# Four-layer transformer trunk: three attention mixers, convolved gated feed-forward, split-precision weights

A Trainium2 kernel in raw Bass, and a series of changes to it. Each change is traced through the code, then its result is given.

The kernel runs four layers over 256 tokens, with weights streamed as units of two halves. Each half lands in one of four w_raw slots; ScalarE rounds it into w_hi (hi_ready) and VectorE subtracts to make w_lo (lo_ready), so the tensor engine can build near-fp32 products from float32r parts. In the feed-forward, each of 22 up_unit turns joins two matmul halves in both_c, applies a three-tap convolution on ScalarE and VectorE, then Silu, a GpSimd product and a new hi/lo split. All engines run their own instruction streams, and only counted semaphores order them. Most counts are formulas in the unit or turn number, so each increment must stand for exactly one half, head or item.

## The inputs

The reference program's inputs, by name, type and shape:

~~~text
x: float32 [1, 256, 1024]
p: float32 [4, 1, 256, 256]
attn_norm: float32 [4, 1024]
w_in_a: float32 [2, 1024, 3088]
b_f: float32 [2, 16]
qn_a: float32 [2, 64]
kn_a: float32 [2, 64]
w_in_b: float32 [1, 1024, 3072]
rel_bias: float32 [1, 257, 16]
qn_b: float32 [1, 64]
kn_b: float32 [1, 64]
w_in_c: float32 [1, 1024, 1280]
sinks: float32 [1, 16]
qn_c: float32 [1, 64]
kn_c: float32 [1, 64]
w_o: float32 [4, 1024, 1024]
ffn_norm: float32 [4, 1024]
w_up: float32 [4, 1024, 5632]
conv_w: float32 [4, 3, 5632]
conv_b: float32 [4, 5632]
w_down: float32 [4, 2816, 1024]
ple_norm: float32 [4, 1024]
w_ple_gate: float32 [4, 1024, 1024]
w_ple_proj: float32 [4, 256, 1024]
~~~

## The kernel

This version passes the check below. Parts that the changes do not touch are left out, as marked.

~~~python
from contextlib import ExitStack
import concourse.bass as bass
from concourse import mybir
import numpy as np
F32 = mybir.dt.float32
F32R = mybir.dt.float32r
ALU = mybir.AluOpType
ACT = mybir.ActivationFunctionType
AX = mybir.AxisListType
P = 128
D = 1024
SEQ = 256
DEPTH = 4
TT = SEQ // P
KC = D // P
HEADS = 16
HD = 64
D_FF = 2816
FC = D_FF // P
PLE = 256
EPS = 1e-6
CHUNK = 64
BIG = 1.0e30
FOX, REL, SWA = 0, 1, 2
MIXER = [i % 3 for i in range(DEPTH)]
UNIT = 2048
HALF = UNIT // 2
RING = 4
RAW = 4
IN_UNITS = {FOX: 12, REL: 12, SWA: 5}
ROW_UNITS = 4
DOWN_UNITS = FC // 2
DOWN_TAIL = 3
FIRST_IN, FIRST_O, FIRST_PLE, FIRST_UP, FIRST_DOWN, FIRST_GATE = [], [], [], [], [], []
# ... lines 35 to 43 left out
UNITS = _u
BLOCKS = {
# ... lines 46 to 49 left out
SEQUENCE = {m: [(0, 0), (1, 0), (0, 1), (1, 1)] + [(i, t) for i in range(2, len(b)) for t in range(TT)]
            for m, b in BLOCKS.items()}
FIRST_BLOCK = [sum(len(BLOCKS[m]) for m in MIXER[:i]) for i in range(DEPTH)]
ITEMS = {m: [s for s in SEQUENCE[m] if b[s[0]][0] != "v"] for m, b in BLOCKS.items()}
VS = {m: [s for s in SEQUENCE[m] if "v" in b[s[0]][0]] for m, b in BLOCKS.items()}
FIRST_ITEM = [sum(len(ITEMS[m]) for m in MIXER[:i]) for i in range(DEPTH)]
FIRST_V = [sum(len(VS[m]) for m in MIXER[:i]) for i in range(DEPTH)]
C_MASKF, C_MASKW, C_MASKB, C_SEL, C_COS, C_SIN, C_END = np.cumsum([0, SEQ, SEQ, 64, HEADS, 64, 128]).tolist()
S_GAIN, S_SINK, S_END = np.cumsum([0, DEPTH * 2 * HD, HEADS]).tolist()
CUM_LO = 32
PAIRS = HEADS // 2
LAG = {FOX: 1, REL: 1, SWA: 2}
EARLY_PIECES = {FOX: 8, REL: 8, SWA: 3}
STEP_PIECES = {FOX: {0: (8, 9), 1: (10, 11), 2: (12,), 3: (13,), 4: (14,), 5: (15,)}, SWA: {0: (3,)}}
STEP_PIECES[REL] = STEP_PIECES[FOX]
ITEMS_AFTER_PIECE = {FOX: {1: (2,), 3: (3,), 6: (4,), 7: (5,)}, SWA: {0: (2,), 1: (3,)}}
ITEMS_AFTER_PIECE[REL] = ITEMS_AFTER_PIECE[FOX]
STEP_ITEMS = {FOX: {1: (6, 7)}, REL: {1: (6, 7)}, SWA: {2: (4,), 3: (5,)}}
RSTD_ORDER = {FOX: range(8), REL: range(8), SWA: (0, 2, 1, 3, 4, 5)}
STEP_O = {FOX: {6: ((0, 0),), 7: ((1, 0),), 8: ((0, 1), (1, 1))},
          SWA: {6: ((0, 0),), 8: ((1, 0), (0, 1)), 9: ((1, 1),), 10: ((2, 0),)}}
STEP_O[REL] = STEP_O[FOX]
O_TAIL = {FOX: ((2, 0), (2, 1), (3, 0), (3, 1)), SWA: ((2, 1), (3, 0), (3, 1))}
O_TAIL[REL] = O_TAIL[FOX]
BEFORE_STEP_V = {FOX: {2: (1,)}, REL: {2: (1,)}, SWA: {}}
STEP_V = {FOX: {1: (0,), 4: (2,), 5: (3,)}, SWA: {}}
STEP_V[REL] = STEP_V[FOX]
STEP_SPLITS = {FOX: {1: (16,), 2: (17, 18), 3: (19,), 4: (20,), 5: (21,), 6: (22,), 7: (23,)},
               SWA: {1: (8,), 2: (9,)}}
STEP_SPLITS[REL] = STEP_SPLITS[FOX]
LAST_UNIT = [u for L in range(DEPTH) for u in (FIRST_PLE[L] - 1, FIRST_GATE[L] - 1, FIRST_GATE[L] + ROW_UNITS - 1)]
def last_block(m):
    return len(BLOCKS[m]) - 1
def item_heads(m, block):
    return 2 if BLOCKS[m][block][0] == "kv" else 8
def pieces(m):
    return [(i, g, t) for i in range(2, len(BLOCKS[m])) for g in range(BLOCKS[m][i][2]) for t in range(TT)]
class Chain:
    def __init__(self, engine, sem):
        self.engine, self.sem, self.n = engine, sem, 0
    def inc(self, ins):
        ins.then_inc(self.sem, 1)
        self.n += 1
    def wait(self):
        self.engine.wait_ge(self.sem, self.n)
def over_units(engine, first, count, body, peel=False):
    turns = count // RING
    def call(j, i):
        u = first + j
        half = lambda q: ((2 * u + q) % RAW, (2 * u + q) // RAW + 1 + (0 if i is None else i * (2 * RING // RAW)))
        body(u if i is None else i * RING + u, u % RING, half, j if i is None else i * RING + j)
    for j in range(RING if peel else 0):
        call(j, None)
    with engine.Fori(int(peel), turns) as i:
        for j in range(RING):
            call(j, i)
    for j in range(turns * RING, count):
        call(j, None)
def half_of(u):
    return lambda q: ((2 * u + q) % RAW, (2 * u + q) // RAW + 1)
def trunk(nc, weights, x_in, p_in, gains, smalls, gainT_in, bf_in, conv, wf_in, rel_in, ident_in, consts_in, out):
    with ExitStack() as ctx:
        sb = lambda name, shape, dt=F32, c=ctx: c.enter_context(nc.sbuf_tensor(name, shape, dt))
        sem = lambda name: ctx.enter_context(nc.semaphore(name))
# ... lines 114 to 126 left out
        ctx.enter_context(nc.sbuf_tensor("pad", [P, 8], F32))
# ... lines 128 to 175 left out
        SC = {FOX: 4, REL: 4, SWA: 6}
# ... lines 177 to 179 left out
        def sc(m, h):
            slot = h % SC[m]
            return sc_tok[:, slot, :] if slot < 4 else sc_gain[:, slot - 4, :]
        psum = ctx.enter_context(nc.psum_tensor("bank", [P, 8, 512], F32))
# ... lines 184 to 193 left out
        def in_bank(i, t):
            return acc[2 * t + i] if i < 2 else acc[2 + t] if i == 3 else acc[t]
        def item_bank(m, i):
            if m == SWA and i >= 4:
                return acc[i - 4]
            return aux[i - 2] if 2 <= i < 4 else aux[2 + i % 2]
        def rstd_count(L, i):
            return FIRST_ITEM[L] + RSTD_ORDER[MIXER[L]].index(i) + 1
        def value_bank(pair):
            return aux[2 + pair % 2]
        def pt_bank(h):
            return acc[2 + h % 2]
        def up_banks(L, slot):
            b = 4 + 2 * ((slot - FIRST_UP[L]) % 2)
            return psum[:, b:b + 2, :]
        o_banks = [acc[0], acc[1], aux[0], aux[1]]
        ple_banks = [aux[2], aux[3], acc[2], acc[3]]
        def row_bank(n, t, b):
            return (o_banks if n % 3 == 1 else acc)[2 * t + b]
# ... lines 213 to 293 left out
        def wait_tile(engine, update, t, b):
            if b == 0:
                engine.wait_ge(half_done, 2 * update + t + 1)
            elif t == 0:
                engine.wait_ge(tile_done, update + 1)
            else:
                engine.wait_ge(unit_used, LAST_UNIT[update] + 1)
        def wait_block(engine, L, i, t):
            if t == 0:
                engine.wait_ge(in_done, FIRST_BLOCK[L] + i + 1)
            else:
                engine.wait_ge(unit_used, FIRST_IN[L] + sum(b[2] for b in BLOCKS[MIXER[L]][:i + 1]))
        def group(L, name):
            return {"o": range(FIRST_O[L], FIRST_O[L] + ROW_UNITS),
                    "down": range(FIRST_GATE[L] - DOWN_TAIL, FIRST_GATE[L]),
                    "gate": range(FIRST_GATE[L], FIRST_GATE[L] + ROW_UNITS)}[name]
        def item_cols(m, n):
            return item_heads(m, ITEMS[m][n][0]) * HD
        def item_place(m, n):
            kind, c, _ = BLOCKS[m][ITEMS[m][n][0]]
            return ((qT_hi, qT_lo) if kind == "q" else (kT_hi, kT_lo)) + (4 * c, 2 if kind == "kv" else 4)
        def item_gain(L, i):
            which = 0 if BLOCKS[MIXER[L]][ITEMS[MIXER[L]][i][0]][0] == "q" else 1
            return gainT[:, L, which:which + 1]
# ... lines 318 to 343 left out
        def _(act):
            own = Chain(act, act_own)
            def split_hi(u, slot, half, first=False, halves=(0, 1)):
                for q in halves:
                    raw, loads = half(q)
                    act.wait_ge(raw_landed[raw], loads * 16)
                    if not first and q == halves[0]:
                        act.wait_ge(unit_used, u - (RING - 1))
                    nc.scalar.activation(w_hi[:, slot, q * HALF:(q + 1) * HALF], w_raw[:, raw, :], ACT.Copy).then_inc(hi_ready, 1)
            def split_next(u):
                if u + RING < UNITS:
                    split_hi(u + RING, u % RING, half_of(u + RING))
            def split_half(first, j):
                u = first + j // 2 + RING
                split_hi(u, u % RING, half_of(u), halves=(j % 2,))
            def later(half):
                return lambda q: (half(q)[0], half(q)[1] + 2 * RING // RAW)
            def split_looped(u, slot, half, k):
                split_hi(u + RING, slot, later(half))
            def square(n, t):
# ... lines 364 to 372 left out
            def round_hT(n, t):
                for b in range(2):
                    act.wait_ge(tr_done, 4 * n + 2 * t + b + 1)
                    nc.scalar.activation(hT_hi[:, 4 * b:4 * b + 4, t * P:(t + 1) * P],
                                         row_bank(n, t, b)[:, :].rearrange("p (c s) -> p c s", c=4),
                                         ACT.Copy).then_inc(hT_hi_ready, 1)
            def sigmoids(L, t):
                for b in range(2):
                    wait_tile(act, 3 * L + 2, t, b)
                    nc.scalar.activation(tok[:, t, b * 512:(b + 1) * 512], acc[2 * t + b][:, :],
                                         ACT.Sigmoid).then_inc(sg_ready, 1)
            def norm(n, units, before=None, between=None):
                units = list(units)
                if before:
                    before(0)
                    split_half(units[0], 0)
                    square(n, 0)
                    split_half(units[0], 1)
                    split_next(units[1])
                else:
                    square(n, 0)
                    for u in units[:-2]:
                        split_next(u)
                round_hT(n, 0)
                if before:
                    before(1)
                if units[:-2]:
                    split_next(units[-2])
                square(n, 1)
                if between:
                    split_next(units[-1])
                    between()
                    round_hT(n, 1)
                else:
                    split_next(units[-1])
                    round_hT(n, 1)
# ... lines 409 to 416 left out
            act.wait_ge(small_landed, 80)
            nc.scalar.activation(wf_hi[:], wf_raw[:], ACT.Copy).then_inc(wf_hi_ready, 1)
            nc.scalar.activation(nsink[:], sink, ACT.Copy, scale=-1.0).then_inc(sink_ready, 1)
            act.wait_ge(consts_landed, 16)
            nc.scalar.activation(sel[:], sel_raw, ACT.Copy).then_inc(sel_ready, 1)
            for L in range(DEPTH):
                m = MIXER[L]
                item0, v0 = FIRST_ITEM[L], FIRST_V[L]
                act.wait_ge(p_landed, 16 * (L + 1))
                nc.scalar.activation(p_hi[:], p_raw[:], ACT.Copy).then_inc(ps_hi, 1)
                def copy_items(*items):
                    for i in items:
# ... lines 429 to 432 left out
                        nc.scalar.activation(hi[:, c:c + k, t * P:(t + 1) * P],
                                             item_bank(m, i)[:, 0:k * P].rearrange("p (c s) -> p c s", c=k),
                                             ACT.Copy, scale=1.0 if m == SWA else item_gain(L, i)).then_inc(qkT_hi_ready, 1)
                def evacuate_item(i):
                    blk, t = ITEMS[m][i]
# ... lines 438 to 440 left out
                    if n >= 3:
                        act.wait_ge(qk_tr, n - 2)
                    nc.scalar.activation(qn[:, n % 3, 0:cols], src[:, 0:cols], ACT.Copy).then_inc(raw_ready, 1)
                    if n:
                        act.wait_ge(hsum_ready, n)
# ... lines 446 to 452 left out
                def evacuate_v(j):
                    blk, t = VS[m][j]
                    c = BLOCKS[m][blk][1]
                    wait_block(act, L, blk, t)
                    nc.scalar.activation(v_hi[:, t, c * 512:(c + 1) * 512], in_bank(blk, t)[:, :], ACT.Copy).then_inc(v_hi_ready, 1)
                def gate_logs():
                    act.wait_ge(f_z, L // 3 + 1)
                    own.inc(nc.scalar.activation(fe[:], fz[:], ACT.Abs))
                    own.wait()
                    own.inc(nc.scalar.activation(fe[:], fe[:], ACT.Exp, scale=-1.0))
                    own.wait()
                    nc.scalar.activation(fe[:], fe[:], ACT.Ln, bias=1.0).then_inc(f_ln, 1)
                def round_cum():
                    act.wait_ge(cum_sum, L // 3 + 1)
                    act.wait_ge(cum_zero, 1)
                    nc.scalar.activation(cum[HD:HD + HEADS, :], fz[:], ACT.Copy)
                    nc.scalar.activation(cum[0:HEADS, :], fz[:], ACT.Copy).then_inc(cum_hi_ready, 1)
                if L == 0:
                    act.wait_ge(gainT_ready, 3)
# ... lines 472 to 506 left out
                def exps(h):
                    g = HEADS * L + h
                    for qb in range(2):
# ... lines 510 to 514 left out
                        nc.scalar.activation(sc(m, h)[:, c0:c1], sc(m, h)[:, c0:c1], ACT.Exp,
                                             bias=nmax[:, qb, h:h + 1], scale=qr[:, qb, h:h + 1] if m == SWA else -1.0,
                                             accum_out=den[:, qb, h:h + 1]).then_inc(p_ready, 1)
                def sink_exps(pair):
                    act.wait_ge(esum_ready, pair + 1)
                    hs = slice(2 * pair, 2 * pair + 2)
                    nc.scalar.activation(esink[:, :, hs], esink[:, :, hs], ACT.Exp).then_inc(esink_ready, 1)
                def round_pT(h):
                    g = HEADS * L + h
                    pair = h // 2
                    act.wait_ge(pt_done, g + 1)
                    if PAIRS * L + pair >= 2:
                        act.wait_ge(pv_done, PAIRS * L + pair - 1)
                    nc.scalar.activation(pT_hi[:, pair % 2, h % 2, :], pt_bank(h)[:, 0:3 * P], ACT.Copy).then_inc(pt_hi_ready, 1)
                def round_o(pair):
                    act.wait_ge(pv_done, PAIRS * L + pair + 1)
                    if m != SWA:
                        act.wait_ge(unit_used, FIRST_IN[L] + (11 if pair < 4 else 12))
# ... lines 533 to 558 left out
                    if m != SWA and LAG[m] <= s < PAIRS + LAG[m]:
                        round_pT(2 * (s - LAG[m]))
                        round_pT(2 * (s - LAG[m]) + 1)
                    copy_items(*STEP_ITEMS[m].get(s, ()))
                    for j in STEP_SPLITS[m].get(s, ()):
                        split_half(first, j)
                    if s == PAIRS + 1:
                        split_next(FIRST_O[L])
                n1 = 3 * L + 1
                split_next(FIRST_O[L] + 1)
                split_next(FIRST_O[L] + 2)
                square(n1, 0)
                square(n1, 1)
                act.wait_ge(ple_first, L + 1)
                for b in range(2):
                    nc.scalar.activation(pp[:, 0, b * 512:(b + 1) * 512], ple_banks[b][:, :], ACT.Copy).then_inc(pp_first, 1)
                round_hT(n1, 0)
                split_half(FIRST_O[L] + 3, 0)
                round_hT(n1, 1)
                split_half(FIRST_O[L] + 3, 1)
                split_next(FIRST_PLE[L])
                def silu(b, count):
                    act.wait_ge(conv_done, count)
                    nc.scalar.activation(gate_c[:, b, :], gate_c[:, b, :], ACT.Silu).then_inc(silu_done, 1)
                def round_g(b, count, k):
                    act.wait_ge(prod_done, count)
                    nc.scalar.activation(gT_hi[:, k, :], gate_c[:, b, :], ACT.Copy).then_inc(gT_hi_ready, 1)
                def up_unit(u, slot, half, k):
                    b = slot % 2
                    act.wait_ge(unit_used, u + 1)
                    if not isinstance(k, int) or FC * L + k >= 1:
                        act.wait_ge(up_sum, k + FC * L)
                    nc.scalar.activation(cross_c[:], up_banks(L, slot)[:, :, SEQ:2 * SEQ], ACT.Copy).then_inc(cross_out, 1)
                    if not isinstance(k, int) or k:
                        silu(1 - b, k + FC * L)
                    act.wait_ge(up_sum, k + (FC * L + 1))
                    c = conv_sb[:, L, k, :]
                    if not isinstance(k, int) or FC * L + k >= 2:
                        act.wait_ge(gT_ready, k + (FC * L - 1))
                    nc.scalar.activation(gate_c[:, b, :], both_c[:, 0, :], ACT.Identity,
                                         bias=c[:, 3:4], scale=c[:, 2:3]).then_inc(conv_first, 1)
                    nc.scalar.activation(up_c[:, b, :], both_c[:, 1, :], ACT.Identity,
                                         bias=c[:, 7:8], scale=c[:, 6:7]).then_inc(conv_first, 1)
                    split_hi(u + RING, slot, later(half), halves=(0,))
                    if not isinstance(k, int) or k:
                        round_g(1 - b, k + FC * L, k + -1)
                    split_hi(u + RING, slot, later(half), halves=(1,))
                act.preload_act_table(ACT.Silu)
                over_units(act, FIRST_UP[L], FC, up_unit, peel=True)
                silu((FIRST_UP[L] + FC - 1) % RING % 2, FC * (L + 1))
                round_g((FIRST_UP[L] + FC - 1) % RING % 2, FC * (L + 1), FC - 1)
                over_units(act, FIRST_DOWN[L], DOWN_UNITS - DOWN_TAIL, split_looped)
                norm(3 * L + 2, group(L, "down"))
                act.preload_act_table(ACT.Sigmoid)
                if L + 1 < DEPTH:
                    norm(3 * L + 3, group(L, "gate"), before=lambda t: sigmoids(L, t))
                else:
                    sigmoids(L, 0)
                    sigmoids(L, 1)
        @block.vector
        def _(dve):
            own = Chain(dve, dve_own)
            def split_lo(u, slot, half, halves=(0, 1)):
                for q in halves:
                    dve.wait_ge(hi_ready, u * 2 + (q + 1))
                    cols = slice(q * HALF, (q + 1) * HALF)
                    nc.vector.tensor_tensor(w_lo[:, slot, cols], w_raw[:, half(q)[0], :], w_hi[:, slot, cols].bitcast(F32),
                                            ALU.subtract).then_inc(lo_ready, 1)
            def split_next(u):
                if u + RING < UNITS:
                    split_lo(u + RING, u % RING, half_of(u + RING))
            def split_half(first, j):
                u = first + j // 2 + RING
                split_lo(u, u % RING, half_of(u), halves=(j % 2,))
            def split_looped(u, slot, half, k):
                split_lo(u + RING, slot, half)
            def add_tile(n, t):
                for b in range(2):
                    c = slice(b * 512, (b + 1) * 512)
                    wait_tile(dve, n - 1, t, b)
                    nc.vector.tensor_tensor(x[:, t, c], x[:, t, c], row_bank(n, t, b)[:, :], ALU.add).then_inc(x_ready, 1)
            def add_gated(L, t):
                for b in range(2):
# ... lines 642 to 646 left out
                    own.inc(nc.vector.tensor_tensor(tok[:, t, c], tok[:, t, c], pp[:, t, c], ALU.mult))
                    own.wait()
                    nc.vector.tensor_tensor(x[:, t, c], x[:, t, c], tok[:, t, c], ALU.add).then_inc(x_ready, 1)
            def normalise(n, t):
                dve.wait_ge(rstd_ready, 2 * n + t + 1)
# ... lines 652 to 659 left out
            def rest_hT(n, t):
                for b in range(2):
                    dve.wait_ge(hT_hi_ready, 4 * n + 2 * t + b + 1)
                    part = (slice(None), slice(4 * b, 4 * b + 4), slice(t * P, (t + 1) * P))
                    nc.vector.tensor_tensor(hT_lo[part], row_bank(n, t, b)[:, :].rearrange("p (c s) -> p c s", c=4),
                                            hT_hi[part].bitcast(F32), ALU.subtract).then_inc(hT_ready, 1)
            def norm(n, units, add, between=None):
                units = list(units)
                add(0)
                if n % 3 == 0:
                    split_half(units[0], 0)
                    normalise(n, 0)
                    split_half(units[0], 1)
                    split_half(units[1], 0)
                    rest_hT(n, 0)
                    split_half(units[1], 1)
                    add(1)
                    split_next(units[-2])
                else:
                    normalise(n, 0)
                    for u in units[:-2]:
                        split_next(u)
                    rest_hT(n, 0)
                    split_next(units[-2])
                    add(1)
                if between:
                    split_next(units[-1])
                    normalise(n, 1)
                    between()
                    rest_hT(n, 1)
                else:
                    normalise(n, 1)
                    split_next(units[-1])
                    rest_hT(n, 1)
# ... lines 694 to 705 left out
            for L in range(DEPTH):
# ... lines 707 to 720 left out
                def turn_item(i):
# ... lines 722 to 740 left out
                    ins.then_inc(rope_s_ready, 1)
                def rest_items(*items):
                    for i in items:
                        n = item0 + i
                        dve.wait_ge(qkT_hi_ready, n + 1)
                        hi, lo, c, k = item_place(m, i)
                        t = ITEMS[m][i][1]
                        part = (slice(None), slice(c, c + k), slice(t * P, (t + 1) * P))
                        src = item_bank(m, i)[:, 0:k * P].rearrange("p (c s) -> p c s", c=k)
                        if m == SWA:
                            ins = nc.vector.tensor_tensor(lo[part], src, hi[part].bitcast(F32), ALU.subtract)
                        else:
                            ins = nc.vector.scalar_tensor_tensor(lo[part], src, item_gain(L, i), hi[part].bitcast(F32),
                                                                 ALU.mult, ALU.subtract)
                        ins.then_inc(qkT_ready, 1)
# ... lines 756 to 769 left out
                def gate_in():
                    k = L // 3
                    dve.wait_ge(f_done, k + 1)
                    nc.vector.tensor_scalar(fz[:], aux[1][0:HEADS, 0:SEQ], bf[:, k:k + 1], None, ALU.add).then_inc(f_z, 1)
                def gate_sum():
                    k = L // 3
                    own.inc(nc.vector.tensor_scalar(fmin[:], fz[:], 0.0, None, ALU.min))
                    own.wait()
                    dve.wait_ge(f_ln, k + 1)
                    nc.vector.tensor_tensor_scan(fz[:], fmin[:], fe[:], 0.0, ALU.add, ALU.subtract).then_inc(cum_sum, 1)
                def rest_cum():
                    dve.wait_ge(cum_hi_ready, L // 3 + 1)
                    for r in (HD + CUM_LO, CUM_LO):
                        ins = nc.vector.tensor_tensor(cum[r:r + HEADS, :], fz[:], cum[0:HEADS, :].bitcast(F32), ALU.subtract)
                    ins.then_inc(cum_ready, 1)
# ... lines 785 to 831 left out
                def mask_scores(h):
                    g = HEADS * L + h
                    dve.wait_ge(s_done, g + 1)
                    if h >= SC[m]:
                        dve.wait_ge(pt_done, g - SC[m] + 1)
                    if m == REL:
                        dve.wait_ge(bias_ready, h // 2 + 1)
                    for qb in range(2):
                        c0, c1 = (0, P) if qb == 0 else (P, 3 * P)
                        table = rel[:, (h // 2) % 2, h % 2, :] if m == REL else maskF if m == FOX else maskW
                        nc.vector.tensor_tensor_reduce(out=sc(m, h)[:, c0:c1], in0=aux[h % 2][:, qb * SEQ:qb * SEQ + c1 - c0],
                                                       in1=table[:, P * (1 - qb):SEQ], scale=-1.0 if m == REL else 1.0,
                                                       scalar=-3.0e38 if m == SWA else 3.0e38, op0=ALU.add,
                                                       op1=ALU.max if m == SWA else ALU.min,
                                                       accum_out=nmax[:, qb, h:h + 1]).then_inc(s_min, 1)
                def sink_sums(pair):
                    hs = slice(2 * pair, 2 * pair + 2)
                    dve.wait_ge(s_min, 2 * (HEADS * L + 2 * pair + 2))
                    dve.wait_ge(hrstd_ready, item0 + (4 if pair < 4 else 6))
                    own.inc(nc.vector.tensor_tensor(nmax[:, :, hs], nmax[:, :, hs], qr[:, :, hs], ALU.mult))
                    own.wait()
                    nc.vector.scalar_tensor_tensor(nmax[:, :, hs], nmax[:, :, hs], -1.0,
                                                   nsink[:, hs].unsqueeze(1).to_broadcast([P, 2, 2]),
                                                   ALU.mult, ALU.min).then_inc(max_ready, 1)
                    dve.wait_ge(max_ready, pair + 1)
                    nc.vector.tensor_tensor(esink[:, :, hs], nmax[:, :, hs], sink[:, hs].unsqueeze(1).to_broadcast([P, 2, 2]),
                                            ALU.add).then_inc(esum_ready, 1)
                def invert_sums(h):
                    dve.wait_ge(p_ready, 2 * (HEADS * L + h + 1))
                    if m == SWA:
                        dve.wait_ge(esink_ready, h // 2 + 1)
                        own.inc(nc.vector.tensor_tensor(den[:, :, h:h + 1], den[:, :, h:h + 1], esink[:, :, h:h + 1], ALU.add))
                        own.wait()
                    nc.vector.reciprocal(den[:, :, h:h + 1], den[:, :, h:h + 1]).then_inc(rden_ready, 1)
                def rest_pT(h):
                    pair = h // 2
                    dve.wait_ge(pt_hi_ready, HEADS * L + h + 1)
                    nc.vector.tensor_tensor(pT_lo[:, pair % 2, h % 2, :], pt_bank(h)[:, 0:3 * P],
                                            pT_hi[:, pair % 2, h % 2, :].bitcast(F32), ALU.subtract).then_inc(pt_ready, 1)
                def rest_o(pair):
                    dve.wait_ge(o_hi_ready, PAIRS * L + pair + 1)
                    for e in range(2):
                        r = slice(e * HD, (e + 1) * HD)
                        ins = nc.vector.tensor_tensor(hT_lo[r, pair, :], value_bank(pair)[r, e * SEQ:(e + 1) * SEQ],
                                                      hT_hi[r, pair, :].bitcast(F32), ALU.subtract)
                    ins.then_inc(o_ready, 1)
                if m == SWA:
                    dve.wait_ge(sink_ready, 1)
                for s in range(PAIRS + LAG[m] + 2):
                    for j in BEFORE_STEP_V[m].get(s, ()):
                        rest_v(j)
                    if s < PAIRS:
                        mask_scores(2 * s)
                        mask_scores(2 * s + 1)
                        if m == SWA:
                            sink_sums(s)
                    if m == SWA:
                        if LAG[m] <= s < PAIRS + LAG[m]:
                            rest_pT(2 * (s - LAG[m]))
                            rest_pT(2 * (s - LAG[m]) + 1)
                        if s >= LAG[m] + 2:
                            rest_o(s - LAG[m] - 2)
                    else:
                        for j in STEP_SPLITS[m].get(s - 1, ()):
                            split_half(first, j)
                    if s < PAIRS:
                        invert_sums(2 * s)
                        invert_sums(2 * s + 1)
                    if m == SWA:
                        for j in STEP_SPLITS[m].get(s - 1, ()):
                            split_half(first, j)
                    else:
                        if s >= LAG[m] + 2:
                            rest_o(s - LAG[m] - 2)
                        for j in STEP_V[m].get(s, ()):
                            rest_v(j)
                        if LAG[m] <= s < PAIRS + LAG[m]:
                            rest_pT(2 * (s - LAG[m]))
                            rest_pT(2 * (s - LAG[m]) + 1)
                    rest_items(*STEP_ITEMS[m].get(s, ()))
                    if m == SWA and s < 2:
                        sum_item(4 + s)
                        turn_item(4 + s)
                    if s == PAIRS + 1:
                        split_next(FIRST_O[L])
                n1 = 3 * L + 1
                split_next(FIRST_O[L] + 1)
                split_half(FIRST_O[L] + 2, 0)
                add_tile(n1, 0)
                split_half(FIRST_O[L] + 2, 1)
                add_tile(n1, 1)
                normalise(n1, 0)
                normalise(n1, 1)
                rest_hT(n1, 0)
                split_half(FIRST_O[L] + 3, 0)
                rest_hT(n1, 1)
                split_half(FIRST_O[L] + 3, 1)
                dve.wait_ge(unit_used, FIRST_PLE[L] + 1)
                for b in range(2):
                    nc.vector.tensor_copy(pp[:, 1, b * 512:(b + 1) * 512], ple_banks[2 + b][:, :]).then_inc(pp_second, 1)
                split_next(FIRST_PLE[L])
                def up_unit(u, slot, half, k):
                    b = slot % 2
                    c = conv_sb[:, L, k, :]
                    dve.wait_ge(cross_out, k + (FC * L + 1))
                    if not isinstance(k, int) or FC * L + k >= 1:
                        dve.wait_ge(conv_done, k + FC * L)
                    nc.vector.tensor_tensor(both_c[:], up_banks(L, slot)[:, :, 0:SEQ], cross_c[:], ALU.add).then_inc(up_sum, 1)
                    if not isinstance(k, int) or k:
                        split_lo(u + (RING - 1), (slot - 1) % RING, lambda q: ((half(q)[0] - 2) % RAW, None), halves=(1,))
                    dve.wait_ge(conv_first, k * 2 + (2 * FC * L + 2))
                    for tap in (1, 0):
                        lag = 2 - tap
                        for side, buf in ((0, gate_c), (1, up_c)):
                            if tap == 0:
                                dve.wait_ge(conv_tap, k * 2 + (2 * FC * L + side + 1))
                            ins = nc.vector.scalar_tensor_tensor(
                                buf[:, b, lag:SEQ], both_c[:, side, 0:SEQ - lag],
                                c[:, 4 * side + tap:4 * side + tap + 1], buf[:, b, lag:SEQ], ALU.mult, ALU.add)
                            if tap == 1:
                                ins.then_inc(conv_tap, 1)
                    ins.then_inc(conv_done, 1)
                    split_lo(u + RING, slot, half, halves=(0,))
                over_units(dve, FIRST_UP[L], FC, up_unit, peel=True)
                split_half(FIRST_UP[L], 2 * FC - 1)
                over_units(dve, FIRST_DOWN[L], DOWN_UNITS - DOWN_TAIL, split_looped)
                norm(3 * L + 2, group(L, "down"), lambda t: add_tile(3 * L + 2, t))
                if L + 1 < DEPTH:
                    norm(3 * L + 3, group(L, "gate"), lambda t: add_gated(L, t))
                else:
                    add_gated(L, 0)
                    add_gated(L, 1)
        @block.gpsimd
        def _(pool):
            own = Chain(pool, pool_own)
            def load_gain(n):
                pool.wait_ge(tok_ready, 4 * n)
                pool.dma_start(gain[:], bass.AP(gains.tensor, n * D, [[0, P], [1, D]])).then_inc(gain_landed, 16)
            def load_bias(pair):
                pool.dma_start(rel[:, pair % 2, :, :], rel_in[:, 2 * pair:2 * pair + 2, :]).then_inc(rel_landed[pair % 2], 16)
            def rsqrt(dst, src, width, done):
                own.inc(nc.gpsimd.tensor_scalar(src, src, EPS, None, ALU.add))
                own.wait()
                nc.gpsimd.tensor_tensor(dst, src, neghalf[:, 0:width], ALU.pow).then_inc(done, 1)
            def norm_rstd(n):
                for t in range(TT):
                    pool.wait_ge(ssq_ready, 2 * n + t + 1)
                    own.inc(nc.gpsimd.tensor_tensor(ssq[:, t, 0:1], ssq[:, t, 0:1], ssq[:, t, 1:2], ALU.add))
                    own.wait()
                    rsqrt(rstd[:, t:t + 1], ssq[:, t, 0:1], 1, rstd_ready)
            own.inc(nc.gpsimd.memset(neghalf[:], -0.5))
            own.wait()
            pool.dma_start(small[:], bass.AP(smalls.tensor, 0, [[0, P], [1, S_END]])).then_inc(small_landed, 16)
            pool.dma_start(gainT[:], gainT_in).then_inc(small_landed, 16)
# ... lines 986 to 993 left out
            for L in range(DEPTH):
                if MIXER[L] != SWA:
                    nc.gpsimd.tensor_scalar(gainT[:, L, 0:1], gainT[:, L, 0:1], HD ** -0.5 if MIXER[L] == REL else -(HD ** -0.5),
                                            None, ALU.mult).then_inc(gainT_ready, 1)
            own.inc(nc.gpsimd.tensor_scalar(hgain[:, :, 0, :], hgain[:, :, 0, :], HD ** -0.5, None, ALU.mult))
            own.wait()
            for L in range(DEPTH):
                m = MIXER[L]
# ... lines 1002 to 1012 left out
                if m == SWA:
                    for which in range(2):
                        for table, a in ((cos.unsqueeze(2).to_broadcast([P, TT, 2, HD // 2]), 0), (sin, 1)):
                            own.inc(nc.gpsimd.tensor_tensor(
# ... lines 1017 to 1019 left out
                                ALU.mult))
                    own.wait()
                def item_rstd(i):
                    n, heads = item0 + i, item_heads(m, ITEMS[m][i][0])
# ... lines 1024 to 1035 left out
                def turn_item(i):
# ... lines 1037 to 1043 left out
                    own.inc(nc.gpsimd.tensor_tensor(rope_c[:, 0:cols].rearrange("p (h d) -> p h d", d=HD),
                                                    qn[:, n % 3, 0:cols].rearrange("p (h d) -> p h d", d=HD),
                                                    rtab[:, which, 0, t, :].unsqueeze(1).to_broadcast([P, heads, HD]), ALU.mult))
                    own.wait()
                    pool.wait_ge(rope_s_ready, i + 1)
                    copies = item_place(m, i)[3] * P // cols
                    part = lambda a: a.rearrange("p (h d) -> p h d", d=HD).unsqueeze(2).to_broadcast([P, heads, copies, HD])
                    nc.gpsimd.tensor_tensor(qn[:, n % 3, 0:copies * cols].rearrange("p (h c d) -> p h c d", c=copies, d=HD),
                                            part(rope_c[:, 0:cols]), part(rope_s[:, i % 2, 0:cols]), ALU.add).then_inc(qn_ready, 1)
                    pool.wait_ge(qn_ready, n + 1)
                def prepare_bias(pair):
                    pool.wait_ge(rel_landed[pair % 2], 16 * (pair // 2 + 1))
                    r = rel[:, pair % 2, :, SEQ - CHUNK:SEQ]
                    nc.gpsimd.tensor_tensor(r, r, maskB.unsqueeze(1).to_broadcast([P, 2, CHUNK]), ALU.add).then_inc(bias_ready, 1)
                def normalise_p(h):
                    pool.wait_ge(rden_ready, HEADS * L + h + 1)
                    for c, qb in ((slice(0, P), 0), (slice(P, 3 * P), 1)):
                        nc.gpsimd.tensor_scalar(sc(m, h)[:, c], sc(m, h)[:, c], den[:, qb, h:h + 1], 1.0,
                                                ALU.mult, ALU.mult).then_inc(pn_ready, 1)
# ... lines 1063 to 1094 left out
                load_gain(3 * L + 2)
                def up_unit(u, slot, half, k):
                    b = slot % 2
                    pool.wait_ge(silu_done, k + (FC * L + 1))
                    nc.gpsimd.tensor_tensor(gate_c[:, b, :], gate_c[:, b, :], up_c[:, b, :], ALU.mult).then_inc(prod_done, 1)
                    pool.wait_ge(gT_hi_ready, k + (FC * L + 1))
                    nc.gpsimd.tensor_tensor(gT_lo[:, k, :], gate_c[:, b, :], gT_hi[:, k, :].bitcast(F32), ALU.subtract).then_inc(gT_ready, 1)
                over_units(pool, FIRST_UP[L], FC, up_unit)
                norm_rstd(3 * L + 2)
# ... lines 1104 to 1106 left out
        def _(pe):
            def three(out_ap, l_hi, l_lo, r_hi, r_lo, start, stop):
                nc.tensor.matmul(out_ap, l_hi, r_hi, start=start, stop=False, skip_group_check=True)
                nc.tensor.matmul(out_ap, l_hi, r_lo, start=False, stop=False, skip_group_check=True)
                return nc.tensor.matmul(out_ap, l_lo, r_hi, start=False, stop=stop, skip_group_check=True)
            def transpose_tok(n, t):
                for b in range(2):
# ... lines 1114 to 1118 left out
                    last.then_inc(tr_done, 1)
            def rows_unit(first, k, count, t, left_hi, left_lo, banks, chunks=(0, 1)):
                slot = (first + k) % RING
                ts = slice(t * P, (t + 1) * P)
# ... lines 1123 to 1132 left out
                return last
            def last_rows_unit(first, k, count, t, left_hi, left_lo, banks):
                slot = (first + k) % RING
                ts = slice(t * P, (t + 1) * P)
# ... lines 1137 to 1146 left out
            def wait_unit(u):
                pe.wait_ge(lo_ready, u * 2 + 2)
            def second_pass(first, ks, count, left_hi, left_lo, next_norm):
                for k in ks:
                    if k == ks[-1] and next_norm is not None:
                        transpose_tok(next_norm, 0)
                    rows = last_rows_unit if k == ks[-1] else rows_unit
                    rows(first, k, count, 1, left_hi, left_lo, acc).then_inc(unit_used, 1)
            pe.wait_ge(ident_landed, 16)
            transpose_tok(0, 0)
# ... lines 1157 to 1336 left out
                def up_unit(u, slot, half, k):
                    wait_unit(u)
                    if not isinstance(k, int) or FC * L + k >= 2:
                        pe.wait_ge(up_sum, k + (FC * L - 1))
                    for side in range(2):
                        for c in range(KC):
                            if side == 0 and c in (0, KC // 2):
                                pe.wait_ge(hT_ready, 4 * (n0 + 1) + (3 if c == 0 else 4))
                            col = slice(c * 256 + side * P, c * 256 + (side + 1) * P)
                            into = up_banks(L, slot)[:, side, :]
                            nc.tensor.matmul(into, w_hi[:, slot, col], hT[:, c, :, :], start=c == 0, stop=c == KC - 1,
                                             skip_group_check=True)
                            last = nc.tensor.matmul(into[:, 0:SEQ], w_lo[:, slot, col], hT_hi[:, c, :], start=False,
                                                    stop=c == KC - 1, skip_group_check=True)
                    last.then_inc(unit_used, 1)
# ... lines 1352 to 1387 left out
def row_units(w):
    w = w.reshape(w.shape[0] // (2 * P), 2, P, D)
    return [a.transpose(1, 0, 2).reshape(P, UNIT) for a in w]
def up_units(w):
    w = w.reshape(KC, P, 2, FC, P)
    return [w[:, :, :, j].transpose(1, 0, 2, 3).reshape(P, UNIT) for j in range(FC)]
# ... lines 1394 to 1410 left out
def kernel(**inputs):
# ... lines 1412 to 1425 left out
    arrays = {
# ... lines 1427 to 1431 left out
        "gainT_in": np.tile(np.stack(heads).transpose(2, 0, 1), (2, 1, 1)),
# ... lines 1433 to 1441 left out
    args = {k: nc.dram_tensor(k, val.shape, F32, kind="ExternalInput").ap() for k, val in arrays.items()}
    out = nc.dram_tensor("out", (SEQ, D), F32, kind="ExternalOutput").ap()
# ... lines 1444 to 1447 left out
~~~

## The check

Each version is built for the chip and then run in the instruction-level simulator with its race detector on. The run must end, and the outputs must be finite and agree with the reference within bounds. A version can fail by a data race (a PSUM bank conflict among them), a semaphore race, a deadlock, NaN or inf, wrong values, a read of memory that it has not written, or a refusal by the build. The simulator fills memory that was never written with NaN and refuses most reads of bytes that still belong to an earlier tile.

## Change 1, to the kernel above

~~~diff
--- before.py
+++ after.py
@@ -934,8 +934,6 @@
                     b = slot % 2
                     c = conv_sb[:, L, k, :]
                     dve.wait_ge(cross_out, k + (FC * L + 1))
-                    if not isinstance(k, int) or FC * L + k >= 1:
-                        dve.wait_ge(conv_done, k + FC * L)
                     nc.vector.tensor_tensor(both_c[:], up_banks(L, slot)[:, :, 0:SEQ], cross_c[:], ALU.add).then_inc(up_sum, 1)
                     if not isinstance(k, int) or k:
                         split_lo(u + (RING - 1), (slot - 1) % RING, lambda q: ((half(q)[0] - 2) % RAW, None), halves=(1,))
~~~

The change removes the vector engine's wait on conv_done that stood before the add into both_c in up_unit. Two things are to be checked: whether the tap 0 reads of both_c in one unit are still ordered before the next unit's write of it, and whether the ScalarE Identity reads of both_c are ordered before that write through conv_first.

In up_unit tap 0 reads both_c twice, gate side first, and only the up-side instruction reports it, through `ins.then_inc(conv_done, 1)`. The add of unit k + 1 writes all of both_c and now waits for cross_out alone. ScalarE raises that count after waiting for unit_used and for up_sum at k + 1 + FC * L, which unit k's add raised before its taps. ScalarE asks for unit k's conv_done in `silu(1 - b, k + FC * L)`, which stands after the cross copy. VectorE's own conv_tap waits reach no further than the two tap 1 instructions. So at L = 0 the add of unit 1 overwrites both_c with no semaphore covering unit 0's gate-side tap 0 read: a data race. In the strict FIFO queue two more VectorE instructions stand in between; the rule broken is the simulator's, and what a chip would do is not shown here.

The two Identity reads each raise conv_first, and `dve.wait_ge(conv_first, k * 2 + (2 * FC * L + 2))` demands both before the taps. Those reads stay ordered before the next write.

Verdict: it fails with a data race.

Result: the version failed with a data race.

~~~text
RaceCondition: Single-core race (core 0)
WRITE(both_c) without proper synchronization with prior op READ(both_c) which is DVE instruction #207, but this WRITE is only synchronized with DVE instructions through #206.
Prior Instruction I-3593 : DVE TensorScalarPtr wait:S[conv_tap]>=1 out=[dt.float32@gate_c_set+258:[[512, 128], [1, 254]]] in=[dt.float32@both_c_set:[[512, 128], [1, 254]], dt.float32@conv_sb_set:[[704, 128], [1, 1]], dt.float32@gate_c_set+258:[[512, 128], [1, 254]]] op0=AluOpType.mult reverse0=False op1=AluOpType.add reverse1=False apply_transpose=False is_tensor_scalar_addr=False is_scalar_tensor_tensor=True is_tensor_tensor_scan=False negate_second_output=False 
[cut]
~~~

## Change 2, to the kernel above

~~~diff
--- before.py
+++ after.py
@@ -589,8 +589,7 @@
                     if not isinstance(k, int) or FC * L + k >= 1:
                         act.wait_ge(up_sum, k + FC * L)
                     nc.scalar.activation(cross_c[:], up_banks(L, slot)[:, :, SEQ:2 * SEQ], ACT.Copy).then_inc(cross_out, 1)
-                    if not isinstance(k, int) or k:
-                        silu(1 - b, k + FC * L)
+                    split_hi(u + RING, slot, later(half), halves=(0,))
                     act.wait_ge(up_sum, k + (FC * L + 1))
                     c = conv_sb[:, L, k, :]
                     if not isinstance(k, int) or FC * L + k >= 2:
@@ -599,14 +598,13 @@
                                          bias=c[:, 3:4], scale=c[:, 2:3]).then_inc(conv_first, 1)
                     nc.scalar.activation(up_c[:, b, :], both_c[:, 1, :], ACT.Identity,
                                          bias=c[:, 7:8], scale=c[:, 6:7]).then_inc(conv_first, 1)
-                    split_hi(u + RING, slot, later(half), halves=(0,))
-                    if not isinstance(k, int) or k:
-                        round_g(1 - b, k + FC * L, k + -1)
                     split_hi(u + RING, slot, later(half), halves=(1,))
+                    act.wait_ge(conv_done, k + (FC * L + 1))
+                    nc.scalar.activation(gate_c[:, b, :], gate_c[:, b, :], ACT.Silu).then_inc(silu_done, 1)
+                    act.wait_ge(prod_done, k + (FC * L + 1))
+                    nc.scalar.activation(gT_hi[:, k, :], gate_c[:, b, :], ACT.Copy).then_inc(gT_hi_ready, 1)
                 act.preload_act_table(ACT.Silu)
-                over_units(act, FIRST_UP[L], FC, up_unit, peel=True)
-                silu((FIRST_UP[L] + FC - 1) % RING % 2, FC * (L + 1))
-                round_g((FIRST_UP[L] + FC - 1) % RING % 2, FC * (L + 1), FC - 1)
+                over_units(act, FIRST_UP[L], FC, up_unit, peel=L == 0)
                 over_units(act, FIRST_DOWN[L], DOWN_UNITS - DOWN_TAIL, split_looped)
                 norm(3 * L + 2, group(L, "down"))
                 act.preload_act_table(ACT.Sigmoid)
@@ -934,11 +932,8 @@
                     b = slot % 2
                     c = conv_sb[:, L, k, :]
                     dve.wait_ge(cross_out, k + (FC * L + 1))
-                    if not isinstance(k, int) or FC * L + k >= 1:
-                        dve.wait_ge(conv_done, k + FC * L)
                     nc.vector.tensor_tensor(both_c[:], up_banks(L, slot)[:, :, 0:SEQ], cross_c[:], ALU.add).then_inc(up_sum, 1)
-                    if not isinstance(k, int) or k:
-                        split_lo(u + (RING - 1), (slot - 1) % RING, lambda q: ((half(q)[0] - 2) % RAW, None), halves=(1,))
+                    split_lo(u + RING, slot, half, halves=(0,))
                     dve.wait_ge(conv_first, k * 2 + (2 * FC * L + 2))
                     for tap in (1, 0):
                         lag = 2 - tap
@@ -951,9 +946,8 @@
                             if tap == 1:
                                 ins.then_inc(conv_tap, 1)
                     ins.then_inc(conv_done, 1)
-                    split_lo(u + RING, slot, half, halves=(0,))
-                over_units(dve, FIRST_UP[L], FC, up_unit, peel=True)
-                split_half(FIRST_UP[L], 2 * FC - 1)
+                    split_lo(u + RING, slot, half, halves=(1,))
+                over_units(dve, FIRST_UP[L], FC, up_unit)
                 over_units(dve, FIRST_DOWN[L], DOWN_UNITS - DOWN_TAIL, split_looped)
                 norm(3 * L + 2, group(L, "down"), lambda t: add_tile(3 * L + 2, t))
                 if L + 1 < DEPTH:
~~~

The change finishes each unit's Silu and gT_hi rounding inside its own up_unit turn, drops the vector wait on conv_done, and moves the half splits and peeling. Two things are to be checked: whether cross_out orders each write of both_c after the previous unit's tap reads, and whether the waits on hi_ready, conv_done and prod_done can all be met in the new order.

VectorE's up-side tap 0 of unit k raises conv_done, and the gate-side tap stands before it in a queue that the Trainium skill's PSUM page calls strict FIFO. ScalarE executes `act.wait_ge(conv_done, k + (FC * L + 1))` inside turn k, ahead of the cross copy of turn k + 1. That copy raises the cross_out count which the next add into both_c awaits, so cross_out carries the tap reads. The Identity reads are covered by conv_first, awaited before the taps.

ScalarE raises cross_out, splits half 0, waits for up_sum, runs both Identities, splits half 1, then waits for conv_done. VectorE raises up_sum before it needs half 0's hi_ready, and conv_done before it needs half 1's. Neither wait closes a circle. GpSimd raises prod_done after this turn's silu_done, and the gT_hi_ready it awaits before that is the previous turn's, so the last wait is met too.

Both sides handle 44 halves in 22 turns, so no closing `split_half` is owed. `peel=L == 0` skips the gT_ready wait where its count would be -1; at L = 1 it starts at 21.

Verdict: it passes the check.

Result: the version passed the check.

## Change 3, on top of change 2

~~~diff
--- before.py
+++ after.py
@@ -589,7 +589,8 @@
                     if not isinstance(k, int) or FC * L + k >= 1:
                         act.wait_ge(up_sum, k + FC * L)
                     nc.scalar.activation(cross_c[:], up_banks(L, slot)[:, :, SEQ:2 * SEQ], ACT.Copy).then_inc(cross_out, 1)
-                    split_hi(u + RING, slot, later(half), halves=(0,))
+                    if not isinstance(k, int) or k:
+                        silu(1 - b, k + FC * L)
                     act.wait_ge(up_sum, k + (FC * L + 1))
                     c = conv_sb[:, L, k, :]
                     if not isinstance(k, int) or FC * L + k >= 2:
@@ -946,8 +947,9 @@
                             if tap == 1:
                                 ins.then_inc(conv_tap, 1)
                     ins.then_inc(conv_done, 1)
-                    split_lo(u + RING, slot, half, halves=(1,))
-                over_units(dve, FIRST_UP[L], FC, up_unit)
+                    split_lo(u + RING, slot, half, halves=(0,))
+                over_units(dve, FIRST_UP[L], FC, up_unit, peel=True)
+                split_half(FIRST_UP[L], 2 * FC - 1)
                 over_units(dve, FIRST_DOWN[L], DOWN_UNITS - DOWN_TAIL, split_looped)
                 norm(3 * L + 2, group(L, "down"), lambda t: add_tile(3 * L + 2, t))
                 if L + 1 < DEPTH:
~~~

The change puts a silu call for the previous unit in place of the first split_hi in ScalarE's up_unit, and makes the vector engine's last split take half 0, with a peel and a closing split_half. Two things are to be checked: whether hi_ready and lo_ready count each weight half once and in order, and whether each gate_c buffer receives Silu once per silu_done count.

FIRST_UP[0] is 12 + 4 + 1 = 17, so turn k = 0 prepares unit 21: halves 42 and 43, in raw slots 2 and 3. ScalarE's turn keeps only `split_hi(u + RING, slot, later(half), halves=(1,))`, one hi_ready increment. VectorE's turn holds `split_lo(u + RING, slot, half, halves=(0,))` twice. The first takes half 42 from w_raw slot 2 and raises lo_ready to the count that stands for half 42, which gives the slot up to half 46. The second, after conv_done, reads slot 2 again behind the same hi_ready count, already met. Nothing orders that read against the load of half 46, so it is a data race.

Each turn's own Silu raises silu_done. In layer 0, from k = 1 on, `silu(1 - b, k + FC * L)` applies Silu to the previous gate_c buffer a second time and raises silu_done again. In turn 1 hi_ready is also one short of the first split_lo's count, which would block VectorE. Both faults need k = 1; the second read of slot 2 stands in turn 0 and is met first.

Verdict: it fails with a data race.

Result: the version failed with a data race.

~~~text
RaceCondition: Single-core race (core 0)
READ(w_raw) without proper synchronization with prior op WRITE(w_raw) that updates raw_landed2 to 192, but this READ only waited on raw_landed2 >= 176. The prior op is SDMA packets on HWDGE queue of SP (qSPDynamicHW) engines 0,1,2,3,4,5,6,7,8,9,10,11,12,13,14,15 (#50 on engine 0).
Prior Instruction I-94 :  SP DMACopy out=[dt.float32@w_raw_set+2048:[[4096, 128], [1, 1024]], R64[SP_bcreg0_lo:SP_bcreg0_hi]] in=[dt.float32@weights_set:R[SP_tmp_92][[1024, 128], [1, 1024]], R64[SP_bcreg0_lo:SP_bcreg0_hi]] queue=qSPDynamicHW mode=Copy oob_is_err=True cce_op=AluOpType.bypass single_packet=False ant_dge_precooked=True  update:S[raw_landed2]+=16
[cut]
~~~

## Change 4, to the kernel above

~~~diff
--- before.py
+++ after.py
@@ -858,11 +858,14 @@
                                             ALU.add).then_inc(esum_ready, 1)
                 def invert_sums(h):
                     dve.wait_ge(p_ready, 2 * (HEADS * L + h + 1))
-                    if m == SWA:
-                        dve.wait_ge(esink_ready, h // 2 + 1)
-                        own.inc(nc.vector.tensor_tensor(den[:, :, h:h + 1], den[:, :, h:h + 1], esink[:, :, h:h + 1], ALU.add))
-                        own.wait()
                     nc.vector.reciprocal(den[:, :, h:h + 1], den[:, :, h:h + 1]).then_inc(rden_ready, 1)
+                def invert_with_sinks(pair):
+                    hs = slice(2 * pair, 2 * pair + 2)
+                    dve.wait_ge(p_ready, 2 * (HEADS * L + 2 * pair + 2))
+                    dve.wait_ge(esink_ready, pair + 1)
+                    own.inc(nc.vector.tensor_tensor(den[:, :, hs], den[:, :, hs], esink[:, :, hs], ALU.add))
+                    own.wait()
+                    nc.vector.reciprocal(den[:, :, hs], den[:, :, hs]).then_inc(rden_ready, 2)
                 def rest_pT(h):
                     pair = h // 2
                     dve.wait_ge(pt_hi_ready, HEADS * L + h + 1)
@@ -883,23 +886,31 @@
                     if s < PAIRS:
                         mask_scores(2 * s)
                         mask_scores(2 * s + 1)
+                        if m != SWA and s == 0:
+                            split_next(first + 7)
+                            rest_items(5)
                         if m == SWA:
                             sink_sums(s)
                     if m == SWA:
                         if LAG[m] <= s < PAIRS + LAG[m]:
                             rest_pT(2 * (s - LAG[m]))
                             rest_pT(2 * (s - LAG[m]) + 1)
+                        rest_items(*STEP_ITEMS[m].get(s, ()))
+                        if 1 <= s < 4:
+                            invert_with_sinks(s - 1)
                         if s >= LAG[m] + 2:
                             rest_o(s - LAG[m] - 2)
                     else:
                         for j in STEP_SPLITS[m].get(s - 1, ()):
                             split_half(first, j)
-                    if s < PAIRS:
+                    if m != SWA and s < PAIRS:
                         invert_sums(2 * s)
                         invert_sums(2 * s + 1)
                     if m == SWA:
                         for j in STEP_SPLITS[m].get(s - 1, ()):
                             split_half(first, j)
+                        if 3 <= s < PAIRS:
+                            invert_with_sinks(s)
                     else:
                         if s >= LAG[m] + 2:
                             rest_o(s - LAG[m] - 2)
~~~

The change inverts SWA sums by pair in invert_with_sinks and adds calls of rest_items and split_next to the vector engine's step loop. Two things are to be checked: whether invert_with_sinks covers every pair once, with rden_ready counting heads as normalise_p expects, and whether each item and weight half is handled exactly once across all calls, so that qkT_ready and lo_ready keep their meaning.

For SWA, `if 1 <= s < 4` inverts pairs 0, 1 and 2, and `if 3 <= s < PAIRS` inverts pairs 3 to 7, in rising order. Each reciprocal adds 2 to rden_ready after p_ready has counted both heads, so normalise_p's `HEADS * L + h + 1` still counts heads. This place holds.

Layer 0 is FOX, with first = 0. Its STEP_SPLITS start at j = 16, and split_half maps that to unit 16 // 2 + RING = 12. Since lo_ready numbers halves consecutively, unit 11 is already counted when the step loop begins. The added `split_next(first + 7)` at s == 0 splits unit 7 + RING = 11 again. ScalarE has no matching new split, and the hi_ready counts for unit 11 are long met, so VectorE does not wait. Half 22 sat in raw slot 22 % 4 = 2, whose next tenant is half 26, released once half 22 was counted in lo_ready. The repeated read of slot 2 is unordered against that load: a data race.

SWA also calls rest_items twice for items 4 and 5, but only in layer 2.

Verdict: it fails with a data race.

Result: the version failed with a data race.

~~~text
RaceCondition: Single-core race (core 0)
READ(w_raw) without proper synchronization with prior op WRITE(w_raw) that updates raw_landed2 to 112, but this READ only waited on raw_landed2 >= 96. The prior op is SDMA packets on HWDGE queue of SP (qSPDynamicHW) engines 0,1,2,3,4,5,6,7,8,9,10,11,12,13,14,15 (#30 on engine 0).
Prior Instruction I-94 :  SP DMACopy out=[dt.float32@w_raw_set+2048:[[4096, 128], [1, 1024]], R64[SP_bcreg0_lo:SP_bcreg0_hi]] in=[dt.float32@weights_set:R[SP_tmp_92][[1024, 128], [1, 1024]], R64[SP_bcreg0_lo:SP_bcreg0_hi]] queue=qSPDynamicHW mode=Copy oob_is_err=True cce_op=AluOpType.bypass single_packet=False ant_dge_precooked=True  update:S[raw_landed2]+=16
[cut]
~~~
